# A change to a kernel

A Trainium2 kernel in raw Bass. Each change is traced through the code before it is run; then its result is given, and at the end why.

## The inputs

From the reference program:

~~~python
D_MODEL = 2048
BATCH = 1
SEQ = 128
DEPTH = 2
DEC_BATCH = 1
DEC_SEQ = 128
PAST_LEN = 128
GRID_W = 64
ROPE_THETA = 10000.0
Q_BLOCK = 128
EPS = 1e-6
HEAD_DIM = 128
N_EVEN = (DEPTH + 1) // 2
N_ODD = DEPTH // 2
DA_HEADS = 8
DA_SUB = HEAD_DIM // 2
GQ_HEADS = 8
GQ_KV_HEADS = 2
GQ_REP = GQ_HEADS // GQ_KV_HEADS
ML_HEADS = 8
ML_DK = 128
ML_DV = 128
ML_CHUNK = 64
ML_CONV = 3
MLA_HEADS = 8
MLA_Q_RANK = 512
MLA_KV_RANK = 256
MLA_NOPE = 128
MLA_ROPE = 64
MLA_V = 128
D_FF = 5632
FFN_CONV = 3
EVEN_WIDTHS = (DA_HEADS * HEAD_DIM, DA_HEADS * HEAD_DIM, DA_HEADS * HEAD_DIM,
               GQ_HEADS * HEAD_DIM, GQ_KV_HEADS * HEAD_DIM, GQ_KV_HEADS * HEAD_DIM)
ODD_WIDTHS = (ML_HEADS * ML_DK, ML_HEADS * ML_DK, ML_HEADS * ML_DV, ML_HEADS * ML_DV,
              4 * ML_HEADS, MLA_Q_RANK, MLA_KV_RANK, MLA_ROPE)
EVEN_IN = sum(EVEN_WIDTHS)
ODD_IN = sum(ODD_WIDTHS)
EVEN_MIX = DA_HEADS * HEAD_DIM + GQ_HEADS * HEAD_DIM
~~~

The reference program's inputs, by name, type and shape:

~~~text
x_prompt: float32 [1, 128, 2048]
x_sample: float32 [1, 128, 2048]
cache_da_k: float32 [1, 1, 8, 2, 128, 64]
cache_da_v: float32 [1, 1, 8, 128, 128]
cache_gq_k: float32 [1, 1, 2, 128, 128]
cache_gq_v: float32 [1, 1, 2, 128, 128]
cache_mla_ckv: float32 [1, 1, 128, 256]
cache_mla_kpe: float32 [1, 1, 128, 64]
state_ml_C: float32 [1, 1, 2, 8, 128, 128]
state_ml_n: float32 [1, 1, 2, 8, 128]
state_ml_m: float32 [1, 1, 2, 8]
c: float32 [1, 2048]
c_ctx: float32 [2048]
norm1_g: float32 [2, 2048]
norm2_g: float32 [2, 2048]
w_mod: float32 [2, 2048, 12288]
b_mod: float32 [2, 12288]
even_w_in: float32 [1, 2048, 4608]
even_w_out: float32 [1, 2048, 2048]
da_lambda: float32 [1, 4, 64]
da_subln_g: float32 [1, 128]
gq_q_norm_g: float32 [1, 128]
gq_k_norm_g: float32 [1, 128]
odd_w_in: float32 [1, 2048, 4960]
odd_w_out: float32 [1, 2048, 2048]
ml_conv_w: float32 [1, 3, 2048]
ml_conv_b: float32 [1, 2048]
ml_gate_b: float32 [1, 32]
ml_norm_g: float32 [1, 128]
mla_q_norm_g: float32 [1, 512]
mla_w_uq: float32 [1, 512, 1536]
mla_kv_norm_g: float32 [1, 256]
mla_w_ukv: float32 [1, 256, 2048]
ffn_w_up: float32 [2, 2048, 11264]
ffn_conv_w: float32 [2, 3, 11264]
ffn_conv_b: float32 [2, 11264]
ffn_w_down: float32 [2, 5632, 2048]
final_norm_g: float32 [2048]
~~~

## The kernel

This version passes the check below. Parts that the changes do not touch are left out, as marked.

~~~python
from contextlib import ExitStack
import concourse.bass as bass
import numpy as np
from concourse import mybir
F32 = mybir.dt.float32
F32R = mybir.dt.float32r
ALU = mybir.AluOpType
ACT = mybir.ActivationFunctionType
X_AXIS = mybir.AxisListType.X
P = 128
D = 2048
KD = D // P
T = 128
NT = 2 * T
DEPTH = 2
GRID_W = 64
EPS = 1e-6
HEADS = 8
KV_HEADS = 2
SUB = 64
Q_RANK, KV_RANK = 512, 256
NOPE = 128
D_FF = 5632
KF = D_FF // P
EVEN_TILES = 36
EVEN_ORDER = (8, 6, 7, 0, 2, 4, 1, 3, 5)
LAM_INIT = 0.8 - 0.6
MASKED = -1.0e30
RAW = 8
SPLIT = 4
CHUNKS = 2
SLABW = 512
GROUP = SLABW // P
MOD_SLABS = KD // CHUNKS
BATCH = 4
LEAD_COLUMNS = 48
# ... lines 37 to 42 stand in the diff
C_SEL = 1280
C_SUM = 1408
C_COLUMN = 1410
NCONST = 1441
QUAD = 32
QUADS = P // QUAD
def constants():
    c = np.zeros((P, NCONST), np.float32)
    c[:, C_IDENT:C_IDENT + P] = np.eye(P)
    c[:, C_ONES:C_ONES + P] = 1.0
    t = np.arange(T)
    for width, rot, cos, sin in ((SUB, C_ROT_SUB, C_COS_SUB, C_SIN_SUB), (P, C_ROT_HD, C_COS_HD, C_SIN_HD)):
        quarter = width // 4
        inv = np.float32(10000.0) ** (-np.arange(quarter, dtype=np.float32) / quarter)
        for f in range(P):
            g = f % width
            axis, half, j = g // (2 * quarter), (g // quarter) % 2, g % quarter
            pos = (t // GRID_W if axis == 0 else t % GRID_W).astype(np.float32)
            angle = pos * inv[j]
            c[f, cos:cos + T] = np.cos(angle)
            c[f, sin:sin + T] = np.sin(angle)
            if half == 0:
                c[f + quarter, rot + f] = -1.0
            else:
                c[f - quarter, rot + f] = 1.0
    c[:, C_MASK:C_MASK + T] = np.where(t[:, None] <= t[None, :], 0.0, MASKED)
    c[:, C_MASK + T:C_MASK + 2 * T] = np.where(t[:, None] >= t[None, :], 0.0, MASKED)
    for direction in range(2):
        for kind in range(2):
            for stream in range(2):
                for h in range(HEADS):
                    col = C_SEL + 16 * (4 * direction + 2 * kind + stream) + 8 * stream + h
                    c[16 * direction + 8 * kind + h, col] = 1.0
    c[:, C_COLUMN + 15] = 1.0
    return c
PARAMS = (
    ("b_mod", DEPTH * 6 * KD), ("norm1_g", DEPTH * KD), ("norm2_g", DEPTH * KD), ("final_norm_g", KD),
    ("ffn_conv_w", DEPTH * 3 * 2 * KF), ("ffn_conv_b", DEPTH * 2 * KF), ("ml_conv_w", 3 * 2 * HEADS),
    ("ml_conv_b", 2 * HEADS), ("c_ctx", KD), ("c", KD), ("da_subln_g", 1), ("gq_q_norm_g", 1),
    ("gq_k_norm_g", 1), ("ml_norm_g", 1), ("mla_q_norm_g", Q_RANK // P), ("mla_kv_norm_g", KV_RANK // P),
)
ODD_TAIL = ((4 * D // 2, 416), (4 * D // 2 + 416, 448))
# ... lines 85 to 128 left out
        self.sem, self.base = sem, 0
    def at(self, n):
        return self.base + n
# ... lines 132 to 198 left out
    for at, (f, i, s) in enumerate(line):
# ... lines 200 to 218 left out
    for freed, at, f, i, s, after in due:
# ... lines 220 to 237 left out
def trunk(nc, ins, outs):
    ctx = ExitStack()
    with ctx:
# ... lines 241 to 262 left out
        banks = ctx.enter_context(nc.psum_tensor("banks", [P, 8, 512], F32))
        part = ctx.enter_context(ExitStack())
        block = part.enter_context(nc.Block())
        ident = const[:, C_IDENT:C_IDENT + P]
# ... lines 267 to 475 left out
        def turn_mod(pe, f, i, p):
# ... lines 477 to 480 left out
            for t in range(GROUP):
                mm = pe.transpose(banks[:, f.mod_bank(p), P * t:P * t + P], mod_rows[:, P * t:P * t + P], ident)
# ... lines 483 to 533 left out
                return tile_products(pe, o % SPLIT, f.first_bank(g), operand(o, k), k == 0, k == f.per_group - 1, out, more)
            return product_stream(pe, f, one, left, beside, mod_steps)
        with ExitStack() as scope:
            lam_rows = sb("lam_rows", [P, 4 * SUB], scope=scope)
            lam_prod = sb("lam_prod", [P, 2 * SUB], scope=scope)
            lam_sum = sb("lam_sum", [P, 2], scope=scope)
            first = ph[order[0]]
            @block.sync
            def _(sp):
                sp.dma_start(par[:], ins["params"]).then_inc(small_in.sem, 16)
                sp_first(sp)
            @block.scalar
            def _(act):
                act.dma_start(const[:], ins["constants"]).then_inc(tokens_in.sem, 16)
                act.dma_start(lam_rows[:], ins["da_lambda"].rearrange("a b c -> a (b c)")
                              .broadcast_to([P, 4 * SUB])).then_inc(lam_in.sem, 16)
                act.dma_start(x[:], ins["x"]).then_inc(tokens_in.sem, 16)
                act.dma_start(m0[:], ins["m0"]).then_inc(state_in.sem, 16)
                act.dma_start(gate_b[:], ins["gate_b"]).then_inc(state_in.sem, 16)
                act.wait_ge(small_in.sem, 16)
                act.wait_ge(dve_step.sem, 1)
                act.activation(cond[:, :, 2:4], par[:, PCOL["c_ctx"]:PCOL["c_ctx"] + 2 * KD]
                               .rearrange("p (s k) -> p k s", s=2), ACT.Silu).then_inc(act_step.sem, 1)
                act.wait_ge(dve_step.sem, 3)
                act.activation(lam_sum[:], lam_sum[:], ACT.Exp).then_inc(act_step.sem, 1)
            @block.vector
            def _(dve):
                dve.memset(cond[:], 0.0).then_inc(dve_step.sem, 1)
                dve.wait_ge(lam_in.sem, 16)
                lr = lam_rows[:].rearrange("p (a b c) -> p a b c", a=2, b=2)
                dve.tensor_tensor(lam_prod[:].rearrange("p (a c) -> p a c", a=2), lr[:, :, 0], lr[:, :, 1],
                                  ALU.mult).then_inc(dve_step.sem, 1)
                dve.wait_ge(dve_step.sem, 2)
                dve.tensor_reduce(lam_sum[:], lam_prod[:].rearrange("p (a c) -> p a c", a=2), X_AXIS,
                                  ALU.add).then_inc(dve_step.sem, 1)
                dve.wait_ge(act_step.sem, 2)
                dve.tensor_tensor(lam[:], lam_sum[:, 0:1], lam_sum[:, 1:2], ALU.subtract
                                  ).then_inc(dve_step.sem, 1)
                dve.wait_ge(dve_step.sem, 4)
                dve.tensor_scalar(lam[:], lam[:], LAM_INIT, None, ALU.add).then_inc(dve_step.sem, 1)
            small_in.advance(16)
            act_step.advance(2)
# ... lines 576 to 583 stand in the diff
                                   const[:, C_ONES:C_ONES + 2], start=True, stop=True)
                mm.then_inc(norm_summed.sem, 1)
                pe.wait_ge(norm_inv.sem, norm_inv.at(1))
                for st in range(2):
# ... lines 588 to 593 stand in the diff
            def on_dve(dve):
                dve.wait_ge(norm_summed.sem, norm_summed.at(1))
                dve.tensor_scalar(rt[:].unsqueeze(2), banks[:, SUM_BANK, 0:4].rearrange("p (s n) -> p s n", s=2)[:, :, 0:1],
                                  1.0 / D, EPS, ALU.mult, ALU.add).then_inc(norm_mean.sem, 1)
                dve.wait_ge(norm_root.sem, norm_root.at(1))
                dve.reciprocal(rt[:], rt[:]).then_inc(norm_inv.sem, 1)
                dve.wait_ge(norm_spread.sem, norm_spread.at(1))
            return on_pe, on_act, on_dve
        def norm_over():
            for t in (norm_summed, norm_mean, norm_root, norm_inv, norm_spread):
                t.advance(1)
        def squares_over(passes=1):
            for t, n in ((resid, 8 * passes), (squared, 8), (paired, 7), (folded, 8)):
                t.advance(n)
        def pairs_for(l, vector):
            return (l * 6 + vector + 1) * (KD // GROUP // PAIR)
# ... lines 610 to 616 stand in the diff
                return slice(*spans[b])
            def modulate(act, b):
                act.wait_ge(normed.sem, normed.at(b + 1))
                for k in range(*spans[b]):
                    for st in range(2):
                        tile = h[:, k, T * st:T * st + T]
                        made = act.activation(tile, tile, ACT.Identity, bias=shifts[:, k, st:st + 1],
                                              scale=gains[:, k, st:st + 1])
                made.then_inc(modulated.sem, 1)
                act.wait_ge(modulated.sem, modulated.at(b + 1))
                act.activation(xs[:, tiles(b), 0:NT], h[:, tiles(b)], ACT.Copy).then_inc(xs_hi.sem, 1)
            def multiply(dve, b):
                dve.tensor_tensor(h[:, tiles(b)], x[:, tiles(b)],
                                  banks[:, SPREAD_BANK, 0:NT].unsqueeze(1).broadcast_to([P, spans[b][1] - spans[b][0], NT]), ALU.mult
                                  ).then_inc(normed.sem, 1)
            def low(dve, b):
                dve.wait_ge(xs_hi.sem, xs_hi.at(b + 1))
                dve.tensor_tensor(xs[:, tiles(b), NT:2 * NT], h[:, tiles(b)], xs[:, tiles(b), 0:NT].bitcast(F32),
                                  ALU.subtract).then_inc(xs_lo.sem, 1)
            def on_act(act):
                if not spread:
                    sum_act(act)
                for b in range(lead):
                    modulate(act, b)
                    if between and b >= CHUNKS - 1:
                        between[0](act, b - CHUNKS + 1)
                for b in range(LEAD, SPLIT if between else 0):
                    between[0](act, b)
            def on_dve(dve):
                dve.wait_ge(mod_done.sem, pairs_for(l, 3 * n + 1))
                if n:
                    dve.wait_ge(kv_out.sem, kv_out.at(0))
                dve.scalar_tensor_tensor(gains, scales, 1.0, over(gain, 2), ALU.add, ALU.mult)
                if not spread:
                    sum_dve(dve)
                for b in range(lead):
                    multiply(dve, b)
                    if b:
                        low(dve, b - 1)
                        if between and b >= CHUNKS:
                            between[1](dve, b - CHUNKS)
# ... lines 658 to 676 left out
            return dict(rest=rest, act=on_act, pe=(lambda pe: None) if spread else sum_pe, dve=on_dve, act_at=act_at, dve_at=dve_at, ready=ready, over=over_)
        def project(phases, operands, act_pieces, dve_pieces, moving=(None, None, None, None), products=None,
# ... lines 679 to 784 left out
            for counted, n in zip((A, V, E), before.get("steps", (0, 0, 0))):
# ... lines 786 to 955 left out
        misc_done = tally("misc_done")
# ... lines 957 to 965 left out
        def even_layer(l):
            QA, KA, VA, QB, KB, VB = 0, 8, 16, 24, 32, 34
            VA_P, VB_P, VA_S, VB_S = 0, 8, 10, 18
            SCORE_BANK, TURN_BANK, MISC_BANK = 5, 6, 7
            fm, fe, fb, fa = (ph[k] for k in ("mod", "even_in", ("out_b", 0), ("out_a", 0)))
            IN_SLABS, OUT_SLABS = len(fe.own_at), len(fb.own_at)
            with ExitStack() as scope:
# ... lines 973 to 991 left out
                misc = [(12, "turn", ((VB, 0), (VB + 1, 0), (VB, 1), (VB + 1, 1)), 0), (25, "sums", 0, None),
                        *((28 + n, "spread", (0, n), None) for n in range(5)),
                        (33, "rope", (KB, 2), None), (34, "rope", (QB, 4), None), (35, "rope", (QB + 4, 4), None),
                        (36, "rope", (QA, 4), 3), (41, "rope", (KA, 4), 4),
                        (49, "turn", tuple((VA + h, 0) for h in range(4)), 5),
                        (51, "turn", tuple((VA + h, 1) for h in range(4)), 5),
                        (57, "rope", (QA + 4, 4), 6), (65, "rope", (KA + 4, 4), 7), (67, "sums", 1, None),
# ... lines 999 to 1019 left out
                def misc_ended(eng, kind, arg):
                    eng.wait_ge(misc_done.sem, misc_done.at(nth[kind, arg] + 1))
# ... lines 1022 to 1028 left out
                def scores_of(pe, u):
# ... lines 1030 to 1033 left out
                    if not unit["da"]:
                        g, p = unit["g"], unit["pair"]
                        if p < 0:
                            misc_ended(pe, "spread", (0, 4))
# ... lines 1038 to 1040 left out
                        else:
                            misc_ended(pe, "rope", (QB + 4 * g, 4))
# ... lines 1043 to 1048 left out
                    else:
# ... lines 1050 to 1057 left out
                        else:
                            h = unit["head"]
                            misc_ended(pe, "rope", (KA + 4 * half, 4))
# ... lines 1061 to 1088 left out
                def diagonals(dve, u):
# ... lines 1090 to 1098 left out
                    for r in range(rows):
                        made = dve.tensor_scalar(dg[:, s, r], ident, inv[:, s, r:r + 1], None, ALU.mult)
# ... lines 1101 to 1131 left out
                def value_products(pe, u):
# ... lines 1133 to 1137 left out
                    for m in range(w.shape[1] // P):
# ... lines 1139 to 1144 left out
                        mm = pe.matmul(banks[:, MISC_BANK, P * j:P * j + P], cached if stream and c == 0 else own,
                                       w[:, P * m:P * m + P], start=c == 0, stop=c == chunks - 1)
                    return mm
                def copy_mixed(act, u):
# ... lines 1149 to 1156 left out
                    return act.activation(mixed_tiles(head, n)[:, :, T * stream:T * stream + T],
                                          banks[:, MISC_BANK, 0:P * n].rearrange("p (n t) -> p n t", t=T), ACT.Copy)
# ... lines 1159 to 1165 left out
                def rms_square(act, batch, n):
                    if batch == 0:
                        group_in(act, (0, 1, 1, 2, 2)[n])
                    elif batch == 1:
                        misc_ended(act, "value", GQ + 5)
                        act.wait_ge(keys_out.sem, keys_out.at(16))
                    else:
                        misc_ended(act, "value", GQ + 11)
                    act.activation(rms_squares[batch][n], rms_tiles[batch][n], ACT.Square).then_inc(rms_squared.sem, 1)
                def rms_sums(pe, batch):
                    n = 2 * len(rms_tiles[batch])
                    pe.wait_ge(rms_squared.sem, rms_squared.at(RMS_FIRST[batch] + n // 2))
                    for k in range(n):
                        mm = pe.matmul(banks[0:n, MISC_BANK, 0:NT], const[:, C_COLUMN + 15 - k:C_COLUMN + 15 - k + n],
# ... lines 1180 to 1183 left out
                def rms_mean(dve, batch):
                    n = 2 * len(rms_tiles[batch])
                    factor = 1.0 if batch == 0 else 1.0 - LAM_INIT
                    return dve.tensor_scalar(rms_rows(batch), banks[0:n, MISC_BANK, 0:NT], 1.0 / (P * factor ** 2),
                                             EPS / factor ** 2, ALU.mult, ALU.add)
                def rms_root(act, batch):
                    misc_ended(act, "sums", batch)
# ... lines 1191 to 1194 left out
                def rms_spread(pe, batch, n):
                    rows = 2 * len(rms_tiles[batch])
                    pe.wait_ge(rms_inverted.sem, rms_inverted.at(batch + 1))
                    for j in range(2):
                        k = 2 * n + j
                        mm = pe.matmul(banks[:, MISC_BANK, NT * j:NT * j + NT],
# ... lines 1201 to 1203 left out
                def rms_scale(dve, batch, n):
                    src = rms_tiles[batch][n]
                    by = gain["da_subln_g" if batch else "gq_k_norm_g" if n == 0 else "gq_q_norm_g"]
                    return dve.scalar_tensor_tensor(src, src, by, banks[:, MISC_BANK, :].rearrange("p (n t) -> p n t", n=2),
                                                    ALU.mult, ALU.mult)
                ropes = [arg for _, kind, arg, _ in misc if kind == "rope"]
                def rope_products(pe, tile, n):
                    col = C_ROT_HD if tile >= QB else C_ROT_SUB
                    return pe.matmul(banks[:, MISC_BANK, 0:n * T], const[:, col:col + P], qkv[:, tile:tile + n, T:NT],
                                     start=True, stop=True)
                def rope_add(dve, tile, n):
# ... lines 1215 to 1219 left out
                    if at:
                        misc_ended(dve, "rope", ropes[at - 1])
                    dve.tensor_tensor(tmp, banks[:, MISC_BANK, 0:n * T].rearrange("p (n t) -> p n t", t=T), table(sin),
# ... lines 1223 to 1226 left out
                def turn_products(pe, tiles):
                    for j, (tile, stream) in enumerate(tiles):
                        mm = pe.transpose(banks[:, MISC_BANK, P * j:P * j + P], qkv[:, tile, T * stream:T * stream + T], ident)
                    return mm
                def copy_turned(act, tiles):
                    out = banks[:, MISC_BANK, :].rearrange("p (n t) -> p n t", t=T)
# ... lines 1233 to 1237 left out
                def pe_steps(pe, o):
# ... lines 1239 to 1241 left out
                    for n, (at, kind, arg, group) in enumerate(misc):
# ... lines 1243 to 1248 left out
                        made = (turn_products(pe, arg) if kind == "turn" else rms_sums(pe, arg) if kind == "sums"
                                else rms_spread(pe, *arg) if kind == "spread" else rope_products(pe, *arg) if kind == "rope"
# ... lines 1251 to 1272 left out
                def dve_steps(dve, o):
# ... lines 1274 to 1280 left out
                    for n, (at, kind, arg, _) in enumerate(misc):
                        if at + 1 == o and kind in ("sums", "spread", "rope"):
# ... lines 1283 to 1290 left out
                def mix_ready(eng, pair):
                    eng.wait_ge(slab_used.sem, fe.own(0, IN_SLABS))
                    if pair >= 4:
                        misc_ended(eng, "value", (pair - 4) // 2 * 3 + 2)
                    else:
                        misc_ended(eng, "spread", (1 + pair // 2, pair % 2))
# ... lines 1297 to 1320 left out
                def on_pool(pool):
# ... lines 1322 to 1327 left out
                    for half in range(2):
                        misc_ended(pool, "rope", (QA + 4 * half, 4))
# ... lines 1330 to 1335 left out
                    misc_ended(pool, "spread", (0, 0))
# ... lines 1337 to 1343 left out
                    misc_ended(pool, "turn", tuple((VA + h, 0) for h in range(4, 8)))
# ... lines 1345 to 1347 left out
                sum_pe, sum_act, sum_dve = inverse_norm()
# ... lines 1349 to 1361 left out
                project([fm, fe, fb, fa],
# ... lines 1363 to 1370 left out
                        mod_beside=[dict(pe=sum_pe, act=sum_act, dve=sum_dve)])
# ... lines 1372 to 1374 left out
            for t in (misc_made, misc_done):
                t.advance(len(misc))
            for t in (mix_hi, mix_lo):
                t.advance(len(MIX_AT))
            rope_part.advance(len(ropes))
            inv_signed.advance(len(units) - GQ)
            kv_out.advance(48)
            ffn(l)
        VM, OM, QD, KV, PE_T = 0, 8, 16, 20, 22
        NEG_M, Z, A_, EM, WG = range(5)
        def mlstm(kq, prj, sc, turned, m_end, mix):
            R = 2 * HEADS
            with ExitStack() as scope:
                ee = sb("ee", [P, 4 * HEADS, T], scope=scope)
                va = sb("va", [P, R, P + 1], scope=scope)
                c0 = sb("c0", [P, R, P + 1], scope=scope)
                k_tok = sb("k_tok", [P, HEADS, P], scope=scope)
                qa = sb("qa", [P, R, T], scope=scope)
                den = sb("den", [P, 2, HEADS], scope=scope)
                hbuf = mix[:, HEADS:2 * HEADS].rearrange("p a (b t) -> p (a b) t", t=T)
                part.close()
                with nc.Block() as block:
                    @block.sync
                    def _(sp):
                        sp.dma_start(c0[:], ins["state"]).then_inc(small_in.sem, 16)
                        sp.dma_start(outs["new_ml_m"], m_end[0:HEADS], allow_slow_non_contiguous=True
                                     ).then_inc(stored.sem, 16)
                        sp.wait_ge(stored.sem, stored.at(16))
                    @block.gpsimd
                    def _(pool):
                        pool.memset(va[:, :, P:P + 1], 1.0)
                    @block.scalar
                    def _(act):
                        for b in range(6):
                            act.wait_ge(E.sem, E.at(1 + b))
                            dst = va[:, 4 * b:4 * b + 4, 0:P] if b < 4 else k_tok[:, 4 * b - R:4 * b - R + 4]
                            act.activation(dst, banks[:, 1 + b, :].rearrange("p (n t) -> p n t", t=P), ACT.Copy)
                    @block.tensor
                    def _(pe):
                        tiles = [prj[:, VM + h, T * s:T * s + T] for s in range(2) for h in range(HEADS)]
                        tiles += [kq[:, HEADS + h, 0:T] for h in range(HEADS)]
                        for n, tile in enumerate(tiles):
# ... lines 1417 to 1422 stand in the diff
                    return const[0:R, C_IDENT + n:C_IDENT + n + 1].broadcast_to([R, P])
                with nc.Block() as block:
                    @block.sync
                    def _(sp):
                        sp.wait_ge(small_in.sem, small_in.at(16))
                    @block.tensor
                    def _(pe):
                        for j in range(8):
                            d = j // 4
                            n0 = (4 * j) % R
                            for m in range(4):
                                mm = pe.matmul(banks[:, j, T * m:T * m + T], row(n0 + m), sc[:, NEG_M, d, :],
                                               start=True, stop=True)
                            mm.then_inc(E.sem, 1)
                        for b in range(4):
                            pe.wait_ge(V.sem, V.at(b + 1))
                            for m in range(4):
                                s, h = divmod(4 * b + m, HEADS)
                                mm = pe.matmul(banks[:, b, T * m:T * m + T], kq[:, HEADS + h, T * s:T * s + T],
                                               kq[:, h, T * s:T * s + T], start=True, stop=True)
                        mm.then_inc(E.sem, 1)
                        for b in range(4):
                            pe.wait_ge(V.sem, V.at(b + 5))
                            for m in range(4):
                                d, h = divmod(4 * b + m, HEADS)
                                mm = pe.matmul(banks[:, 4 + b, T * m:T * m + T], row(HEADS + h), sc[:, A_, d, :],
                                               start=True, stop=True)
                        mm.then_inc(E.sem, 1)
                    @block.scalar
                    def _(act):
                        for j in range(8):
                            act.wait_ge(V.sem, V.at(1 + j))
                            act.activation(ee[:, 4 * j:4 * j + 4], ee[:, 4 * j:4 * j + 4], ACT.Exp).then_inc(A.sem, 1)
                    @block.vector
                    def _(dve):
                        for j in range(8):
                            d, n0 = j // 4, (4 * j) % R
                            dve.wait_ge(E.sem, E.at(1 + j))
                            for m in range(4):
                                made = dve.scalar_tensor_tensor(
                                    ee[:, 4 * j + m], banks[:, j, T * m:T * m + T], turned[:, 4 + d, n0 + m:n0 + m + 1],
                                    const[:, C_MASK + T * d:C_MASK + T * d + T], ALU.add, ALU.add)
                            made.then_inc(V.sem, 1)
                        dve.wait_ge(E.sem, E.at(9))
                        dve.wait_ge(A.sem, A.at(8))
                        for d in range(2):
                            part = ee[:, R * d:R * d + R]
                            dve.tensor_tensor(part, banks[:, 0:4].rearrange("p b (m t) -> p (b m) t", t=T), part, ALU.mult)
                        dve.wait_ge(E.sem, E.at(10))
                        for d in range(2):
                            dve.tensor_tensor(qa[:, HEADS * d:HEADS * d + HEADS],
                                              banks[:, 4 + 2 * d:6 + 2 * d].rearrange("p b (m t) -> p (b m) t", t=T),
                                              kq[:, 0:HEADS, T:NT], ALU.mult)
                small_in.advance(16)
                E.advance(10)
                A.advance(8)
                V.advance(8)
                def pair_banks(n):
                    return banks[:, 4 * (n % 2):4 * (n % 2) + 4].rearrange("p b (j w) -> p (b j) w", j=2)
                with nc.Block() as block:
                    @block.tensor
                    def _(pe):
                        for n in range(4):
                            d, s = divmod(n, 2)
                            wait(pe, V.sem, V.at(3 * (n - 2) + 3) if n >= 2 else 0)
                            for h in range(HEADS):
                                out = pair_banks(n)[:, h, 0:P + 1]
                                mm = pe.matmul(out, ee[:, R * d + HEADS * s + h], va[:, HEADS * s + h],
                                               start=True, stop=s == 0)
                                if s == 1:
# ... lines 1493 to 1498 stand in the diff
                        for n in range(4):
                            act.wait_ge(E.sem, E.at(n + 1))
                            if n >= 2:
                                act.wait_ge(V.sem, V.at(3 * (n - 2) + 3))
                            act.activation(den[:, n % 2].unsqueeze(2), pair_banks(n)[:, :, P:P + 1], ACT.Abs
                                           ).then_inc(A.sem, 1)
                    @block.vector
                    def _(dve):
                        for n in range(4):
                            d, s = divmod(n, 2)
                            dn = den[:, n % 2]
                            dve.wait_ge(A.sem, A.at(n + 1))
                            dve.tensor_tensor(dn, dn, turned[:, d, HEADS * s:HEADS * s + HEADS], ALU.max
                                              ).then_inc(V.sem, 1)
                            dve.wait_ge(V.sem, V.at(3 * n + 1))
                            dve.reciprocal(dn, dn).then_inc(V.sem, 1)
                            dve.wait_ge(V.sem, V.at(3 * n + 2))
                            hs = hbuf[:, HEADS * s:HEADS * s + HEADS]
                            dst = hs if d == 0 else ee[:, HEADS * s:HEADS * s + HEADS]
                            dve.tensor_tensor(dst, pair_banks(n)[:, :, 0:P], over(dn, P), ALU.mult
                                              ).then_inc(V.sem, 1)
                        for s in range(2):
                            dve.wait_ge(V.sem, V.at(9 + 3 * s))
                            hs = hbuf[:, HEADS * s:HEADS * s + HEADS]
                            dve.tensor_tensor(hs, hs, ee[:, HEADS * s:HEADS * s + HEADS], ALU.add)
                V.advance(12)
                A.advance(4)
                E.advance(4)
                kw = ee[:, 0:R]
                new_c = c0
                with nc.Block() as block:
                    @block.sync
                    def _(sp):
                        for d in range(2):
                            sp.wait_ge(V.sem, V.at(7 + d))
                            sp.dma_start(outs["new_state"][:, HEADS * d:HEADS * d + HEADS],
                                         new_c[:, HEADS * d:HEADS * d + HEADS]).then_inc(stored.sem, 16)
                        sp.wait_ge(stored.sem, stored.at(32))
                    @block.vector
                    def _(dve):
                        for d in range(2):
                            dve.tensor_tensor(kw[:, HEADS * d:HEADS * d + HEADS], k_tok[:],
                                              over(turned[:, 2 + d, 0:HEADS], P), ALU.mult).then_inc(V.sem, 1)
                        dve.wait_ge(A.sem, A.at(1))
                        r = den[:].rearrange("p a b -> p (a b)")
                        dve.tensor_reduce(r, qa[:], X_AXIS, ALU.add).then_inc(V.sem, 1)
                        dve.wait_ge(V.sem, V.at(3))
                        dve.tensor_scalar(r, r, 1.0 / P, EPS, ALU.mult, ALU.add).then_inc(V.sem, 1)
                        dve.wait_ge(A.sem, A.at(2))
                        dve.reciprocal(r, r).then_inc(V.sem, 1)
                        dve.wait_ge(V.sem, V.at(5))
                        dve.tensor_tensor(hbuf, hbuf, over(r, P), ALU.mult).then_inc(V.sem, 1)
                        for d in range(2):
                            dve.wait_ge(E.sem, E.at(d + 1))
                            dve.tensor_copy(new_c[:, HEADS * d:HEADS * d + HEADS], pair_banks(d)[:, :, 0:P + 1]
                                            ).then_inc(V.sem, 1)
                        for b in range(4):
                            dve.wait_ge(E.sem, E.at(3 + b))
                            s, h = divmod(4 * b, HEADS)
                            dve.scalar_tensor_tensor(
                                mix[:, h:h + 4, T * s:T * s + T], banks[:, b, :].rearrange("p (n t) -> p n t", t=T),
                                par[:, PCOL["ml_norm_g"]:PCOL["ml_norm_g"] + 1], prj[:, OM + h:OM + h + 4, T * s:T * s + T],
                                ALU.mult, ALU.mult)
                    @block.scalar
                    def _(act):
                        act.activation(qa[:], hbuf, ACT.Square).then_inc(A.sem, 1)
                        act.wait_ge(V.sem, V.at(4))
                        r = den[:].rearrange("p a b -> p (a b)")
                        act.activation(r, r, ACT.Sqrt).then_inc(A.sem, 1)
                    @block.tensor
                    def _(pe):
                        for d in range(2):
                            pe.wait_ge(V.sem, V.at(d + 1))
                            for h in range(HEADS):
                                mm = pe.matmul(pair_banks(d)[:, h, 0:P + 1], kw[:, HEADS * d + h], va[:, h],
                                               start=True, stop=True)
                            mm.then_inc(E.sem, 1)
                        pe.wait_ge(V.sem, V.at(6))
                        for b in range(4):
                            if b == 0:
                                pe.wait_ge(V.sem, V.at(7))
# ... lines 1580 to 1585 stand in the diff
                stored.advance(32)
        def latent_and_out(l, lat, mix):
            KEYS = 3 * T
            SCORE_BANK, TURN_BANK, MISC_BANK = 5, 6, 7
            fq, fkv, fa, fb = ph["uq"], ph["ukv"], ph["out_a", l], ph["out_b", l]
            UKV, OUT_A, OUT_B = 8, 12, 28
            SCALE = (NOPE + SUB) ** -0.5
            with ExitStack() as scope:
                qn = sb("qn", [P, HEADS, NT], scope=scope)
                qp = sb("qp", [SUB, HEADS, NT], scope=scope)
                kn = sb("kn", [P, HEADS, KEYS], scope=scope)
                vt = sb("vt", [P, 3, HEADS, P], scope=scope)
                kp = sb("kp", [SUB, KEYS], scope=scope)
                with ExitStack() as early:
                    cq = sb("cq", [P, Q_RANK // P, 2 * NT], F32R, early)
                    ckv_hi = sb("ckv_hi", [P, 2, KEYS], F32R, early)
                    ckv_lo = sb("ckv_lo", [P, 2, KEYS], F32R, early)
                    cached = sb("cached", [P, 2, T], scope=early)
                    top, neg, total, inv = (sb(f"{name}_odd", [P, 2, 4], scope=early) for name in ("top", "neg", "sum", "inv"))
                xs_b = sb("xs_out1b", [P, HEADS, 2 * NT], F32R, scope)
                xs_a = sb("xs_out1a", [P, HEADS, 2 * NT], F32R, scope)
                wt = sb("wt_odd", [P, 2, 2 * NT], scope=scope)
                dg = sb("dg_odd", [P, 2, 4, P], scope=scope)
                tb = sb("tb_out1", [P, GROUP, NT], scope=scope)
                sq = qn[:, 0:GROUP]
                e = lat[:, 0:4].rearrange("p (s n) t -> p s (n t)", s=2)
                units = []
                for half in range(2):
                    for p in range(3):
                        units.append(dict(start=OUT_A + 2 * len(units), rows=4 if p == 0 else 2,
                                          head=4 * half + (2 * p - 2 if p else 0), stream=1 if p else 0))
                misc = [(UKV + 1, "rope", 0), (UKV + 2, "rope", 1),
                        *((unit["start"] + 4, "value", u) for u, unit in enumerate(units))]
                nth = {(kind, arg): n for n, (_, kind, arg) in enumerate(misc)}
                def uq_products(pe, f, i, s, g, k):
                    def tile(half, c, t):
                        first = (NOPE + SUB) * (t % 2) + (0 if t < 2 else NOPE)
                        return half[:, s % SPLIT, c, first:first + (NOPE if t < 2 else SUB)]
                    if g == 0 and k == 0:
                        pe.wait_ge(latent_lo.sem, latent_lo.at(1))
                    for c in range(CHUNKS):
                        n = CHUNKS * k + c
# ... lines 1628 to 1663 left out
                def misc_ended(eng, kind, arg):
                    eng.wait_ge(misc_done.sem, misc_done.at(nth[kind, arg] + 1))
                def keys_of(unit):
                    return 512 // unit["rows"]
                def scores_of(pe, u):
# ... lines 1669 to 1675 left out
                    misc_ended(pe, "rope", unit["head"] // 4)
# ... lines 1677 to 1701 left out
                def diagonals(dve, u):
# ... lines 1703 to 1707 left out
                    for r in range(rows):
                        made = dve.tensor_scalar(dg[:, s, r], ident, inv[:, s, r:r + 1], None, ALU.mult)
# ... lines 1710 to 1726 left out
                def value_products(pe, u):
# ... lines 1728 to 1730 left out
                    for m in range(4):
                        r, c = divmod(m, chunks)
                        mm = pe.matmul(banks[:, MISC_BANK, P * r:P * r + P], vt[:, unit["stream"] + c, unit["head"] + r],
                                       wt[:, u % 2, P * m:P * m + P], start=c == 0, stop=c == chunks - 1)
                    return mm
                def copy_mixed(act, u):
                    unit = units[u]
                    first, rows, stream = HEADS + unit["head"], unit["rows"], unit["stream"]
                    return act.activation(mix[:, first:first + rows, T * stream:T * stream + T],
                                          banks[:, MISC_BANK, 0:P * rows].rearrange("p (n t) -> p n t", t=T), ACT.Copy)
                def rope_products(pe, half):
                    pe.wait_ge(summed.sem, 2 * fq.group(0, 2 * half + 1) + 2)
                    return pe.matmul(banks[0:SUB, MISC_BANK, :], const[0:SUB, C_ROT_SUB:C_ROT_SUB + SUB],
                                     qp[:, 4 * half:4 * half + 4, T:NT], start=True, stop=True)
                def rope_add(dve, half):
                    src, tmp = qp[:, 4 * half:4 * half + 4, T:NT], tb[0:SUB, 0:2].rearrange("p n (s t) -> p (n s) t", s=2)
                    def table(c):
                        return const[0:SUB, c:c + T].unsqueeze(1).broadcast_to([SUB, 4, T])
                    if half:
                        misc_ended(dve, "rope", 0)
                    dve.tensor_tensor(tmp, banks[0:SUB, MISC_BANK, :].rearrange("p (n t) -> p n t", t=T), table(C_SIN_SUB),
                                      ALU.mult)
                    dve.tensor_tensor(src, src, table(C_COS_SUB), ALU.mult).then_inc(rope_part.sem, 1)
                    dve.wait_ge(rope_part.sem, rope_part.at(half + 1))
                    return dve.tensor_tensor(src, src, tmp, ALU.add)
                MIX_AT = ((0, 1), (1, 3), (2, 5), (3, 7), (4, OUT_A + 8), (5, OUT_A + 10), (6, OUT_A + 14), (7, OUT_B))
                def halves_of(pair):
                    dst, n = (xs_a, pair) if pair < 4 else (xs_b, pair - 4)
                    return dst[:, 2 * n:2 * n + 2, 0:NT], dst[:, 2 * n:2 * n + 2, NT:2 * NT]
                def mix_high(act, o):
                    for pair, at in MIX_AT:
                        if at == o:
                            if pair >= 4:
                                misc_ended(act, "value", (1, 2, 4, 5)[pair - 4])
                            act.activation(halves_of(pair)[0], mix[:, 2 * pair:2 * pair + 2], ACT.Copy
                                           ).then_inc(mix_hi.sem, 1)
                def mix_low(dve, o):
                    for pair, at in MIX_AT:
                        if at == o:
                            dve.wait_ge(mix_hi.sem, mix_hi.at(pair + 1))
                            hi, lo = halves_of(pair)
                            dve.tensor_tensor(lo, mix[:, 2 * pair:2 * pair + 2], hi.bitcast(F32), ALU.subtract
                                              ).then_inc(mix_lo.sem, 1)
                def mix_split(pe, g, pair):
                    if g == 0:
# ... lines 1776 to 1781 stand in the diff
                    for u, unit in enumerate(units):
                        if o == unit["start"] + 3:
                            turn_weights(pe, u)
                    for n, (at, kind, arg) in enumerate(misc):
                        if at == o:
                            if n:
                                pe.wait_ge(misc_done.sem, misc_done.at(n))
                            made = rope_products(pe, arg) if kind == "rope" else value_products(pe, arg)
                            made.then_inc(misc_made.sem, 1)
                    for u, unit in enumerate(units):
                        if o == unit["start"]:
                            scores_of(pe, u)
                def act_steps(act, o):
                    for n, (at, kind, arg) in enumerate(misc):
                        if at + 1 == o and kind == "value":
                            act.wait_ge(misc_made.sem, misc_made.at(n + 1))
                            copy_mixed(act, arg).then_inc(misc_done.sem, 1)
                    for u, unit in enumerate(units):
                        if o == unit["start"] + 4:
                            copy_weights(act, u)
                        if o == unit["start"] + 2:
                            exponentials(act, u)
                def dve_steps(dve, o):
                    for u, unit in enumerate(units):
                        if o == unit["start"] + 1:
                            maxima(dve, u)
                        if o == unit["start"] + 3:
                            diagonals(dve, u)
                    for n, (at, kind, arg) in enumerate(misc):
                        if at + 1 == o and kind == "rope":
                            dve.wait_ge(misc_made.sem, misc_made.at(n + 1))
                            rope_add(dve, arg).then_inc(misc_done.sem, 1)
                def beside_at(first, **more):
                    def act_at(act, o):
                        act_steps(act, first + o)
                        mix_high(act, first + o)
                    def dve_at(dve, o):
                        dve_steps(dve, first + o)
                        mix_low(dve, first + o)
                    return dict(act_at=act_at, dve_at=dve_at, pe_at=lambda pe, o: pe_steps(pe, first + o), **more)
                def on_sp(sp):
# ... lines 1823 to 1856 left out
        def odd_layer(l):
            nonlocal block
            with ExitStack() as outer:
                mix = sb("mix1", [P, 2 * HEADS, NT], scope=outer)
                with ExitStack() as scope:
                    lat = sb("lat", [P, 7, NT], scope=scope)
                    with ExitStack() as rec:
# ... lines 1864 to 1870 left out
                        with ExitStack() as inner:
# ... lines 1872 to 1943 left out
                            def gate_turns(pe):
                                pe.wait_ge(gate_step.sem, gate_step.at(10))
                                pe.wait_ge(gate_exp.sem, gate_exp.at(3))
                                for n, kind in enumerate((EM, WG, Z)):
                                    for d in range(2):
                                        tr = pe.transpose(banks[:, GATE_BANK, R * (2 * n + d):R * (2 * n + d) + R],
                                                          sc[:, kind, d, :], ident[0:R, 0:R])
# ... lines 1951 to 2081 left out
        with ExitStack() as scope:
            y_out = sb("y_out", [P, KD, NT], scope=scope)
            g0 = PCOL["final_norm_g"]
            sum_pe, sum_act, sum_dve = inverse_norm()
            @block.sync
            def _(sp):
                for b in range(4):
                    sp.wait_ge(V.sem, V.at(1 + b))
# ... lines 2090 to 2092 left out
            def _(act):
                sum_act(act)
            @block.vector
            def _(dve):
                sum_dve(dve)
                for k in range(KD):
                    st = dve.scalar_tensor_tensor(y_out[:, k], x[:, k], par[:, g0 + k:g0 + k + 1],
                                                  banks[:, SPREAD_BANK, 0:NT], ALU.mult, ALU.mult)
                    if k % 4 == 3:
                        st.then_inc(V.sem, 1)
            @block.tensor
            def _(pe):
                sum_pe(pe)
# ... lines 2106 to 2136 left out
~~~

## The check

Each version is built for the chip and then run in the instruction-level simulator with its race detector on. The run must end, and the outputs must be finite and agree with the reference within bounds. A version can fail by a data race, a semaphore race, a deadlock, NaN or inf, wrong values, a read of memory that it has not written, or a refusal by the build. The simulator fills memory that was never written with NaN and refuses most reads of bytes that still belong to an earlier tile. The race detector takes semaphore waits and drains, with what follows from them, as order. Queue order serves between TensorE's matmuls and transposes, except in the row-tile case below; on another engine it does not order a compute instruction's write after an earlier compute instruction's read, whatever the distance. It also counts as data races, when nothing orders them, two engines on one PSUM bank and 32-partition quadrant, reads included; two matmuls from different row tiles of one tiling mode into one bank and quadrant; and two Pool instructions in which different Q7 cores both read or both write the same 16 partitions, the cores being counted from each operand's start partition. A wait on an engine's compute instruction covers its earlier compute instructions. Most reads of SBUF or PSUM bytes last written under another tensor's name are refused, padding included.

## Change 1, to the kernel above

~~~diff
--- before.py
+++ after.py
@@ -37,6 +37,7 @@
 PAIR = 2
 MOD_GROUPS = 6 * D // SLABW
 MOD_BANK, SPREAD_BANK, SUM_BANK = 4, 6, 7
+IDLE_BANK, IDLE_COLUMN = 5, 160
 C_IDENT, C_ONES, C_ROT_SUB, C_ROT_HD = 0, 128, 256, 384
 C_COS_SUB, C_SIN_SUB, C_COS_HD, C_SIN_HD = 512, 640, 768, 896
 C_MASK = 1024
@@ -576,8 +577,12 @@
             dve_step.advance(5)
         A, V, E = act_step, dve_step, pe_step
         PARTS, LEAD = KD // CHUNKS, 3
-        def inverse_norm():
+        def keep_busy(pe, bank, n):
+            for _ in range(n):
+                pe.matmul(banks[:, bank, IDLE_COLUMN:IDLE_COLUMN + 64], ident, ident[:, 0:64], start=True, stop=True)
+        def inverse_norm(idle=(0, 0)):
             def on_pe(pe):
+                keep_busy(pe, IDLE_BANK, idle[0])
                 pe.wait_ge(folded.sem, folded.at(0))
                 for st in range(2):
                     mm = pe.matmul(banks[:, SUM_BANK, 2 * st:2 * st + 2], sums[:, T * st:T * st + T],
@@ -588,6 +593,7 @@
                     mm = pe.matmul(banks[:, SPREAD_BANK, T * st:T * st + T], over(rt[:, st], P), ident,
                                    start=True, stop=True)
                 mm.then_inc(norm_spread.sem, 1)
+                keep_busy(pe, IDLE_BANK, idle[1])
             def on_act(act):
                 act.wait_ge(norm_mean.sem, norm_mean.at(1))
                 act.activation(rt[:], rt[:], ACT.Sqrt).then_inc(norm_root.sem, 1)
@@ -610,7 +616,7 @@
         def norm_before(l, n, xs, h, spread=0, between=None):
             gains, gain = norm_gain[:, l, n], par[:, PCOL[f"norm{n + 1}_g"] + l * KD:PCOL[f"norm{n + 1}_g"] + (l + 1) * KD]
             shifts, scales = mod[:, l, 3 * n * KD:(3 * n + 1) * KD, :], mod[:, l, (3 * n + 1) * KD:(3 * n + 2) * KD, :]
-            sum_pe, sum_act, sum_dve = inverse_norm()
+            sum_pe, sum_act, sum_dve = inverse_norm((14, 10))
             spans = [(c, c + 1) for c in range(CHUNKS)] + [(CHUNKS * b, CHUNKS * b + CHUNKS) for b in range(1, PARTS)]
             parts, lead = len(spans), LEAD + CHUNKS - 1
             def tiles(b):
@@ -1417,6 +1423,7 @@
                             tr = pe.transpose(banks[:, 1 + n // 4, P * (n % 4):P * (n % 4) + P], tile, ident)
                             if n % 4 == 3:
                                 tr.then_inc(E.sem, 1)
+                        keep_busy(pe, 0, 16)
                 E.advance(6)
                 stored.advance(16)
                 def row(n):
@@ -1493,6 +1500,8 @@
                                     mm = pe.matmul(out, qa[:, HEADS * d + h], c0[:, HEADS * d + h],
                                                    start=False, stop=True)
                             mm.then_inc(E.sem, 1)
+                        pe.wait_ge(V.sem, V.at(9))
+                        keep_busy(pe, 0, 14)
                     @block.scalar
                     def _(act):
                         act.activation(prj[:, OM:OM + HEADS], prj[:, OM:OM + HEADS], ACT.Sigmoid)
@@ -1580,6 +1589,8 @@
                             for m in range(4):
                                 tr = pe.transpose(banks[:, b, P * m:P * m + P], hbuf[:, 4 * b + m], ident)
                             tr.then_inc(E.sem, 1)
+                        pe.wait_ge(V.sem, V.at(8))
+                        keep_busy(pe, IDLE_BANK, 14)
                 V.advance(8)
                 A.advance(2)
                 E.advance(6)
@@ -1776,6 +1787,8 @@
                         pe.wait_ge(mix_lo.sem, mix_lo.at(pair + 1))
                 def out_a_ready(pe, g, k):
                     if g == 0 and k == 0:
+                        misc_ended(pe, "rope", 1)
+                        keep_busy(pe, MISC_BANK, 12)
                         latents_in(pe)
                     mix_split(pe, g, k)
                 def pe_steps(pe, o):
~~~

### Trace

1. The diff, hunk by hunk.
- Constants: `IDLE_BANK, IDLE_COLUMN = 5, 160`.
- `keep_busy(pe, bank, n)`: n matmuls of `ident` by `ident[:, 0:64]` into columns 160 to 223 of a bank, on all partitions, with no increment. `inverse_norm` takes `idle`, and its PE part writes bank 5 before the `folded` wait and again after `norm_spread`.
- `norm_before`: passes (14, 10).
- `mlstm`, first block: 16 matmuls into bank 0 after the 24 transposes.
- `mlstm`, pair block: wait for `V.at(9)`, then 14 into bank 0.
- `mlstm`, last block: wait for `V.at(8)`, then 14 into bank 5.
- `out_a_ready`: wait for `misc_ended(pe, "rope", 1)`, then 12 into bank 7.

2. Operand legality. `ident` is `const[:, C_IDENT:C_IDENT + P]`, fp32, loaded by DMA. The stationary operand is [128,128], the moving one [128,64], and the output [128,64] fp32 occupies bytes 640 to 895 of one 2 KiB bank. TensorE may read SBUF and write PSUM, and start partitions are 0. `const` has no printed writer after its load. `norm_before` and the other sites come after the even layer or inside it, behind `turn_mod` transposes that already use `ident` on this queue. The operand closes.

3. Side effect of `start=True`. The Trainium skill's PSUM page says that a first matmul clears the written bits of the whole 2 KiB bank on the quadrants touched, leaving the data. Could an open accumulation lose its sum? A group open across an insertion would need a later `start=False` matmul in banks 5, 0 or 7. Each `mlstm` insertion stands after its loop has finished. The later printed groups in these banks begin with `start=True`, or are transposes. No printed group is cut in two.

4. `mlstm`, first block. Tile n goes to bank `1 + n // 4`. n=0 gives bank 1, n=12 gives bank 4 and n=23 gives bank 6. ACT reads `banks[:, 1 + b, :]` for b=0..5, hence banks 1 to 6. The new writes go to bank 0, which no engine reads in this block. An earlier reader belongs to the block ended by `part.close()`. The next block's PE rewrites bank 0 in full at j=0 before its increment, and DVE first reads after `E.at(1)`. TensorE matmuls complete in program order, as the skill's TensorE page states, so the idle writes land before that increment. This one is clean.

5. Pair block. `pair_banks(n)` is banks 0 to 3 for even n and 4 to 7 for odd n. DVE gives three increments per trip: n=0 gives 1, 2, 3; n=2 gives 7, 8, 9; n=3 gives 10, 11, 12. Does `V.at(9)` cover all readers of bank 0? The ninth increment sits on the `tensor_tensor` that reads `pair_banks(2)`. ACT's Abs of the same banks increments A to 3, which DVE awaited before increment 7. So ACT and DVE have both finished with banks 0 to 3. n=3 works in banks 4 to 7, and the closing `hs` additions touch SBUF only. Can 9 be reached? DVE at n=2 needs A at 3, and ACT needs E at 3 and V at 3; all these precede the new PE wait, which stands after all four E increments. No cycle exists. V is incremented by DVE alone, so no second increment source can meet the wait.

6. Does the gap matter there? With two slots of 256 columns, data lie in 0..128 and 256..384 of bank 0. Columns 160 to 223 are in the gap, and the values were already consumed. The next PE use, `pair_banks(0)[:, h, 0:P + 1]`, starts afresh. Nothing is damaged.

7. Last block. DVE increments are `kw` 1, 2; reduce 3; mean 4; reciprocal 5; `hbuf` 6; state copies 7 and 8. The copy for d=1 reads banks 4 to 7, so `V.at(8)` means bank 5 is free. The `mix` reads use banks 0 to 3 only, after E at 3 to 6. Eight is reached from `E.at(2)`, which PE has given long before. The value 8 is the exact total before `V.advance(8)`, so the wait is met and not overshot. It holds.

8. `out_a_ready`. `misc` begins with rope 0 at slot 9 and rope 1 at slot 10, so the new wait is `misc_done.at(2)`. The DVE gives it at slot 11, where `at + 1 == o`. Phase `out_a` begins at slot 12 (`OUT_A`). Does PE at slot 12 wait for something DVE can reach only later? At slot 10 PE already waits for `misc_done.at(1)`, given by DVE at slot 10. Thus DVE's slot o is reachable from PE's slot o, and slot 11 is earlier than 12. The needed `misc_made` increment was issued at slot 10. No deadlock follows.

9. Bank 7 at that point. Its last reader is the first `tensor_tensor` of `rope_add(1)`; `misc_done` comes from the last addition behind it, and a wait on a compute instruction covers the engine's earlier compute instructions. The next printed writer of bank 7 is value 0 at slot 16, on the same PE queue, and its readers await `misc_made`. `rows`=4 fills 512 columns with fresh groups. Closed.

10. `norm_before`, trailing ten matmuls. They follow `norm_inv`, which rests on `folded` and so on the finished residual passes. Bank 5 differs from SPREAD_BANK 6 and SUM_BANK 7, which DVE may be reading at this time. A later user of bank 5 is written by PE first. No printed conflict appears.

11. `norm_before`, leading fourteen matmuls. These run before `folded`, so who still reads bank 5? In the even layer, bank 5 is `SCORE_BANK`. PE itself went on to turn the weights and make value products, work downstream of the exponentials that read the scores. The mixed heads that feed the last output products depend on them too, so the score reads are over. Before the odd layer's norm the preceding phase is the FFN, whose `first_bank` and `mod_bank` definitions are left out. A last group's residual read in bank 5 would be an unordered DVE read, and a PSUM bank conflict. The printed lines place MOD_BANK at 4 and keep 5 separate from it, but do not show the FFN's banks. `f.mod_bank(p)` depends on a parameter, so this remains the one open point.

12. Weighing. The `mlstm` and `out_a` sites have waits whose counts match exactly the last readers. The riskiest access is the leading idle burst into bank 5 before `pe.wait_ge(folded.sem, folded.at(0))`. For the even layer the PE's own value products close it; for the FFN the deciding bank map is unseen. No printed line makes a fault, so the version is expected to pass, with a PSUM bank race as the main alternative.

Verdict before the run: it passes the check (chance of passing: 77 in 100).

### Result

The version passed the check. It also gave the right result on a Trainium2 chip.

## Why change 1 passed

A near version failed with a data race:

~~~text
PsumBankConflict: PSUM bank conflict (core 0): DVE READ(banks) and the earlier PE WRITE(banks) both use PSUM bank 7, partitions 0-31, and nothing orders them: the earlier instruction is PE instruction #12490 and engine DVE is only synchronized with PE instructions through #12478.
Prior Instruction I-17249 :  PE Matmult out=[dt.float32@banks_set+3744:[[4096, 128], [1, 64]]] in=[dt.float32@const_set:[[1441, 128], [1, 64]], dt.float32@const_set:[[1441, 128], [1, 128]]] start_tensor_calc=True stop_tensor_calc=True tile_size=(128, 128) tile_position=(0, 0) 
[cut]
~~~

From that version to this one:

~~~diff
--- before.py
+++ after.py
@@ -1788,4 +1788,5 @@
                 def out_a_ready(pe, g, k):
                     if g == 0 and k == 0:
+                        misc_ended(pe, "rope", 1)
                         keep_busy(pe, MISC_BANK, 12)
                         latents_in(pe)
~~~

The place most easily broken is bank 7 in `out_a_ready`. `rope_products(pe, 1)` fills `banks[0:SUB, MISC_BANK, :]`, and the first `tensor_tensor` of `rope_add(dve, 1)` reads it. The idle matmuls then write columns 160 to 223 of the same bank from the PE queue.

The line that keeps this right is `misc_ended(pe, "rope", 1)`. It waits for `misc_done.at(2)`, which the last addition of that `rope_add` increments, and a wait on a compute instruction covers the engine's earlier compute instructions.

The near version lacks only that line. Its message gives PE output offset 3744 = 7 × 512 + 160, moving width 64: a `keep_busy` matmul in `MISC_BANK`. DVE was synchronised through #12478 and the write is #12490, 12 later, which fits the last of the 12 idle matmuls. The DVE instruction is not named; it is likely the rope 1 sine product.

The deciding rule is the check's: two engines on one PSUM bank and quadrant need an order, reads included. The Trainium skill's PSUM page states the same hazard for the chip, whatever the columns.

The `mlstm` bursts use bank 0, unread in its first block, or wait for `V.at(9)` and `V.at(8)`, which cover the last readers.

The trace in hindsight. Steps 8 and 9 decided it: rope 0 and 1 sit at slots 9 and 10, the wait is `misc_done.at(2)`, and bank 7's last reader lies before that increment.

Step 10 is false in "SUM_BANK 7, which DVE may be reading at this time": DVE's read of bank 7 comes before the `reciprocal` that increments `norm_inv`, and PE has waited for that. Of those two banks only bank 6 can still be read; bank 5 stays distinct, so the conclusion stands. Step 12 is false where it gives every `mlstm` site a wait: the first-block burst has none, and needs none because nothing reads bank 0 in that block, as step 4 found.

Step 8 takes the slot pacing and the place of `out_a_ready` from left-out lines. Step 11 rests on left-out FFN and score code; step 12 names that burst the riskiest access, while the near version failed at `MISC_BANK`. The pass settles for the check that no bank 5 conflict was found; why the FFN leaves bank 5 free is still not printed.

To carry over. When filler matmuls are added into a PSUM bank that another engine reads, find the last reader of that bank and the wait on the PE queue that covers it, even if the columns written hold no live data.
